# A change to a kernel

A Trainium2 kernel in raw Bass. Each change is traced through the code before it is run; then its result is given, and at the end why.

## The inputs

From the reference program:

~~~python
D_MODEL = 1024
BATCH = 1
SEQ = 1024
DEPTH = 1
DEC_BATCH = 8
DEC_SEQ = 8
PAST_LEN = 1024
PAGE_SIZE = 128
H_M = 4
DH_M = D_MODEL // 2 // H_M
W_M = H_M * DH_M
H_S = 8
DH_S = D_MODEL // 2 // H_S
W_S = H_S * DH_S
N_IN = 4 * W_M + 2 * H_M + 3 * W_S
MLSTM_CHUNK = 64
SB_QBLOCK = 128
SB_BIAS_INIT = -7.0
GATE_SOFTCAP = 15.0
PEER_HEADS = 8
PEER_NKEYS = 128
PEER_NEXPERTS = PEER_NKEYS * PEER_NKEYS
PEER_DKEY = 256
PEER_TOPK = 16
PEER_BLOCK = 128
EPS = 1e-6
kernel_name = 'hymba_mlstm_stickbreak_peer_step'
~~~

## The kernel

This version passes the check below. Parts that the changes do not touch are left out, as marked.

~~~python
from contextlib import ExitStack
import numpy as np
import concourse.bass as bass
from concourse import mybir
ALU = mybir.AluOpType
ACT = mybir.ActivationFunctionType
AX = mybir.AxisListType
F32 = mybir.dt.float32
BF16 = mybir.dt.bfloat16
I32 = mybir.dt.int32
U32 = mybir.dt.uint32
ds = bass.ds
P = 128
D = 1024
KD = D // P
SEQ = 1024
NT = SEQ // P
NB = 8
SQ = 8
NS = NB * SQ
PAST = 1024
PAGE = 128
NPG = PAST // PAGE
HM, DM = 4, 128
HS, DS = 8, 64
WM, WS = HM * DM, HS * DS
NIN = 4 * WM + 2 * HM + 3 * WS
TT = SEQ + NS
CAP = 15.0
EPS = 1e-6
HIDE = -1e30
PH, NK, DK, TK = 8, 128, 128, 16
NE = NK * NK
KX = PH * TK
HT = 32
D0, D1 = 4, 8
TD = (D1 - D0) * P
GATHER_TILES = [0, 1, 2, 3, NT]
# ... lines 39 to 44 stand in the diff
FAR = float(2 * NE)
STEPS, SOFT_STEP = 2 * PH + 1 + PH + PH // 2 + 1, 2 * PH + PH
EXP_LN = "natural_log_exp_and_others"
class Signal:
    def __init__(self, sem, per=1, ahead=0):
        self.sem, self.per, self.ahead = sem, per, ahead
    def at(self, k, n=None):
# ... lines 52 to 54 left out
def build(nc, io):
    ctx = ExitStack()
    with ctx:
        scopes = [(ctx, [])]
        def sem(name):
            scope, held = scopes[-1]
            held.append(scope.enter_context(nc.semaphore(name)))
            return held[-1]
        def pool_dma_sem(name):
            return ctx.enter_context(nc.semaphore(name))
# ... lines 65 to 88 left out
        mod_d = dram("mod_d", (1 + NB, 6 * D))
        mix_d = dram("mix_d", ((NT + 1) * P, 4 * WM))
        sq_d = dram("sq_d", ((NT + 1) * P, WS))
        x1_d = dram("x1_d", ((NT + 1) * P, D))
        shared = dict(nc=nc, pool_dma_sem=pool_dma_sem, io=io, sem=sem, signal=signal, reached=reached, prime=prime,
                      mod_d=mod_d, mix_d=mix_d, sq_d=sq_d, x1_d=x1_d)
        outer = ExitStack()
        with outer:
# ... lines 97 to 103 left out
            with nc.sbuf_tensor("w_in_sb", [P, KD, NIN], F32) as w_in_sb:
# ... lines 105 to 107 left out
            with nc.sbuf_tensor("cols", [P, NT + 1, P], F32) as cols, \
                 nc.sbuf_tensor("bm_rows", [HM, TT], F32) as bm_rows, \
                 nc.sbuf_tensor("carry_all", [P, HM, NT + NB], F32) as carry_all, \
                 nc.sbuf_tensor("w_out_sb", [P, KD, D], F32) as w_out:
# ... lines 112 to 114 left out
                with nc.sbuf_tensor("hcat_s", [P, D], F32) as hcat_s, \
                     nc.sbuf_tensor("past_K", [P, 2, NPG, WS], F32) as Kp, \
                     nc.sbuf_tensor("past_V", [P, 2, NPG, WS], F32) as Vp, \
                     nc.sbuf_tensor("past_rows", [P, NB * NPG], I32) as rows:
                    shared.update(hcat_s=hcat_s, Kp=Kp, Vp=Vp, rows=rows, past_v_in=pool_dma_sem("past_v_in"),
                                  past_k_in=[pool_dma_sem(f"past_k_in{n}") for n in range(4)])
                    phase(sample_mlstm, **shared)
                    phase(sample_attention, **shared)
# ... lines 123 to 130 stand in the diff
    NC_, CH = 6 * D // 512, 512
    NBUF = 3
    with ExitStack() as ctx:
        sb = lambda n, s, d=F32: ctx.enter_context(nc.sbuf_tensor(n, s, d))
        ps = lambda n, s, d=F32: ctx.enter_context(nc.psum_tensor(n, s, d))
        R = 1 + NB
# ... lines 137 to 166 left out
        def _(pool):
# ... lines 168 to 171 left out
            for n in range(NC_):
                if n >= 2:
                    pool.wait_ge(mod_added, n - 1)
                bias = io["b_ada"][0:1, n * CH:(n + 1) * CH].broadcast_to([R, CH])
# ... lines 176 to 230 left out
def load_rows(eng, dst, mod_d, col, sample):
    if sample:
        src = mod_d[1:1 + NB, col:col + D].unsqueeze(1).broadcast_to([NB, SQ, D])
    else:
        src = mod_d[0:1, col:col + D].broadcast_to([P, D])
    return eng.dma_start(dst, src)
def projection(nc, io, sem, signal, reached, prime, mod_d, mix_d, sq_d, ident, w_in_sb, w_in_loaded, gate_rows, **_):
    with ExitStack() as ctx:
        sb = lambda n, s, d=F32: ctx.enter_context(nc.sbuf_tensor(n, s, d))
        ps = lambda n, s, d=F32: ctx.enter_context(nc.psum_tensor(n, s, d))
        x = sb("x", [P, D])
        gain, shift = sb("gain", [P, D]), sb("shift", [P, D])
# ... lines 243 to 249 left out
        ssq, ssh = sb("ssq", [P, 1]), sb("ssh", [P, 2, HS])
        rstd, rsh = sb("rstd", [P, 1]), sb("rsh", [P, 2, HS])
# ... lines 252 to 258 left out
        consts_in, mods_in = sem("consts_in"), sem("mods_in")
        x_in, x_free = signal("x_in", 16), signal("x_free", 1, 1)
# ... lines 261 to 264 left out
        gate_a, gate_v, gate_t, gate_c = signal("gate_a", 2), signal("gate_v", 3), signal("gate_t"), signal("gate_c")
# ... lines 266 to 283 left out
            def load(k, sample):
                reached(sp, x_free, x_free.ago(k))
                if sample:
                    load_rows(sp, gain[0:NS, :], mod_d, D, True).then_inc(mods_in, 16)
                    load_rows(sp, shift[0:NS, :], mod_d, 0, True).then_inc(mods_in, 16)
                    sp.wait_ge(mods_in, 64)
                    sp.dma_start(x[0:NS, :], io["x_sample"].rearrange("b q d -> (b q) d")).then_inc(x_in.sem, 16)
                else:
                    sp.dma_start(x[:, :], io["x_prompt"][0, ds(k * P, P), :]).then_inc(x_in.sem, 16)
# ... lines 293 to 452 left out
def gates(nc, io, sem, signal, reached, ident, gate_rows, cols, bm_rows, carry_all, sel_head, **_):
    NCH = NT + NB
    with ExitStack() as ctx:
        sb = lambda n, s, d=F32: ctx.enter_context(nc.sbuf_tensor(n, s, d))
        ps = lambda n, s, d=F32: ctx.enter_context(nc.psum_tensor(n, s, d))
# ... lines 458 to 548 left out
    SLOTS = NT * HS
    with ExitStack() as ctx:
        sb = lambda n, s, d=F32: ctx.enter_context(nc.sbuf_tensor(n, s, d))
        ps = lambda n, s, d=F32: ctx.enter_context(nc.psum_tensor(n, s, d))
        gate_a = sb("gate_a_rows", [P, D])
# ... lines 554 to 556 left out
        after = sb("after", [P, P])
# ... lines 558 to 568 left out
        den, ssq, fac = sb("den", [P, 2, HM]), sb("m_ssq", [P, HM]), sb("fac", [P, HM])
# ... lines 570 to 602 left out
            def load(k):
                if k >= 1:
                    sp.wait_ge(mix_free, k)
                    sp.wait_ge(up_out, k)
                sp.dma_start(mx[:, :, :], mix_d[k * P:(k + 1) * P, :].rearrange("p (j n) -> p j n", j=4)).then_inc(mix_in, 16)
                sp.dma_start(v1[:, :, 0:DM], mix_d[k * P:(k + 1) * P, 2 * WM:3 * WM].rearrange("p (h n) -> p h n", h=HM)).then_inc(mix_in, 16)
# ... lines 609 to 962 left out
    at = bass.IndirectOffsetOnAxis(rows[:, g * 2 * NPG + n:g * 2 * NPG + n + 1], 0)
# ... lines 964 to 967 left out
        sb = lambda n, s, d=F32: ctx.enter_context(nc.sbuf_tensor(n, s, d))
# ... lines 969 to 983 left out
        den, ssq, fac, junk = sb("s_den", [NS, 2, HM]), sb("s_ssq", [NS, HM]), sb("s_fac", [NS, HM]), sb("s_junk", [NS, P])
        table, table_f = sb("s_table", [P, NB * NPG], I32), sb("s_table_f", [P, NB * NPG])
        lane, lane_f = sb("s_lane", [P, 1], I32), sb("s_lane_f", [P, 1])
        table_in, lane_set, rows_set = sem("s_table_in"), sem("s_lane_set"), sem("s_rows_set")
        psQ, psN, psE = ps("s_psQ", [P, 2 * HM, NS]), ps("s_psN", [P, NBH]), ps("s_psE", [P, 512])
# ... lines 989 to 1015 left out
            def keep(a, pattern, base, cm, fill):
                pool.affine_select(out=a, in_=a, compare_op=ALU.is_ge, fill=fill, base=base, pattern=pattern, channel_multiplier=cm)
                pool.drain()
# ... lines 1019 to 1176 left out
        sb = lambda n, s, d=F32: ctx.enter_context(nc.sbuf_tensor(n, s, d))
        ps = lambda n, s, d=F32: ctx.enter_context(nc.psum_tensor(n, s, d))
        gate_a = sb("a_gate", [NS, D])
# ... lines 1180 to 1191 left out
        bias = sb("a_bias", [P, 1])
# ... lines 1193 to 1227 left out
            def keep(a, pattern, base, cm, op=ALU.is_ge, fill=0.0):
                pool.affine_select(out=a, in_=a, compare_op=op, fill=fill, base=base, pattern=pattern, channel_multiplier=cm)
                pool.drain()
# ... lines 1231 to 1458 left out
        sb = lambda n, s, d=F32, new=sb: new(f"{name}_{n}", s, d)
# ... lines 1460 to 1464 left out
        self.found, self.found_i = sb("found", [P, KX]), sb("found_i", [P, KX], I32)
        self.gates, self.gsum = sb("gates", [P, PH, TK]), sb("gsum", [P, PH])
# ... lines 1467 to 1469 left out
def choose(dve, c, scores, scores_in, soft_v, soft_a, nth):
# ... lines 1471 to 1518 left out
    dve.tensor_reduce(c.gsum[:, :], c.gates[:, :, :], AX.X, ALU.add)
    dve.drain()
    dve.reciprocal(c.gsum[:, :], c.gsum[:, :])
    dve.drain()
# ... lines 1523 to 1545 stand in the diff
        ps = lambda n, s, d=F32: ctx.enter_context(nc.psum_tensor(n, s, d))
        ident = sb("r_ident", [P, P])
        hT_g = sb("hT_g", [P, KD, P])
        w_q = sb("w_query_sb", [P, 2, KD, 512])
        sub, sub_rows = sb("sub_keys_T", [P, 2, NK]), sb("sub_keys", [P, 2, NK])
        gain, shift = sb("r_gain", [P, D]), sb("r_shift", [P, D])
        xp, hf = sb("r_x", [P, 2, D]), sb("hf", [P, D])
        qT = sb("qT", [P, 2, 4, P])
        sc, sg = sb("scores", [P, 2, 2 * PH, NK]), sb("scores_g", [P, 2 * PH, NK])
        c = Choice(sb, "r")
        number, number_i = sb("number", [P, NK]), sb("number_i", [P, NK], I32)
        ab = sb("ab", [P, 2, KX])
        ssq, rstd = sb("r_ssq", [P, 1]), sb("r_rstd", [P, 1])
# ... lines 1559 to 1591 stand in the diff
                    sp.wait_ge(q_out, n - 1)
                sp.dma_start(w_q[:, n % 2, :, :], io["w_query"][0, :, n % NG * 512:(n % NG + 1) * 512].rearrange("(k p) n -> p k n", p=P)).then_inc(wq_in[n % 2], 16)
            def keep(d, quarter):
                q = d * (P // HT) + quarter
                sp.wait_ge(g_kept, d * (P // GT) + (quarter + 1) * HT // GT)
                sp.dma_start(G_d[q], gs[:, q % NS_, :, :]).then_inc(g_stored[q % NS_], 16)
            load(0)
            for n, name in enumerate(("sub_keys_a", "sub_keys_b")):
                sp.dma_start(sub_rows[:, n, :], io[name][0]).then_inc(sub_in, 16)
# ... lines 1601 to 1631 stand in the diff
        def _(pool):
            pool.iota(number_i[:, :], [[1, NK]], base=0, channel_multiplier=0)
            pool.iota(c.far_i[:, :], [[1, NC]], base=0, channel_multiplier=0)
            pool.memset(ident[:, :], 0.0)
            pool.drain()
            pool.affine_select(out=ident[:, :], in_=ident[:, :], compare_op=ALU.not_equal, fill=1.0, base=0,
# ... lines 1638 to 1643 stand in the diff
            pe.wait_ge(set_up, 1)
            pe.transpose(psT[:, 0:NK], sub_rows[:, 0, :], ident[:, :])
            pe.transpose(psT[:, NK:2 * NK], sub_rows[:, 1, :], ident[:, :]).then_inc(sub_t, 1)
            pe.wait_ge(sub_c, 1)
            def turn(i):
                pe.wait_ge(h_d, i + 1)
# ... lines 1650 to 1655 left out
            def queries(i, k, g):
# ... lines 1657 to 1661 left out
                if n >= 1:
                    pe.wait_ge(q_copied, n)
# ... lines 1664 to 1668 left out
            def score(i, g):
                n = NG * i + g
                pe.wait_ge(q_copied, n + 1)
                if n >= 1:
                    pe.wait_ge(sc_copied, n)
                for u in range(4):
# ... lines 1675 to 1681 stand in the diff
                pe.transpose(psT[:, P:2 * P], ab[:, 1, :], ident[:, :])
                pe.transpose(psT[:, 2 * P:3 * P], c.gates[:, :, :].rearrange("p h k -> p (h k)"), ident[:, :]).then_inc(made_t, 1)
            def spread(i):
                pe.wait_ge(oa_set, i + 1)
                pe.wait_ge(ob_set, i + 1)
                if i >= 2:
                    pe.wait_ge(g_kept, i - 1)
                for t in range(GT):
# ... lines 1690 to 1719 stand in the diff
                    act.wait_ge(q_out, NG * (before(k) + 1))
                act.activation(turned(k, slice(0, 4)), psT[:, 0:512].rearrange("p (j t) -> p j t", t=P)[:, :, 0:rows(k)], ACT.Copy).then_inc(hT_a, 1)
            def copy_queries(i, g):
                n = NG * i + g
# ... lines 1724 to 1737 stand in the diff
                for t in range(GT):
                    m = act.activation(oa[:, i % NO, t, :], oa[:, i % NO, t, :], ACT.Copy, scale=kT[:, d % 2, 2, n * GT + t:n * GT + t + 1])
                m.then_inc(oa_set, 1)
            def keep(i):
                q, t0 = i * GT // HT, i * GT % HT
                act.wait_ge(g_out, i + 1)
# ... lines 1744 to 1761 stand in the diff
                        if 2 <= at < 2 + NG:
# ... lines 1763 to 1795 stand in the diff
                dve.wait_ge(h_t, i + 1)
                if not is_dense(k) and nth_kept[k] >= 1:
                    dve.wait_ge(q_out, NG * (before(k) + 1))
                dve.tensor_copy(turned(k, slice(4, 8)), psT[:, 512:1024].rearrange("p (j t) -> p j t", t=P)[:, :, 0:rows(k)]).then_inc(hT_v, 1)
            def keep_picks(d):
                dve.wait_ge(made_t, d + 1)
                dve.tensor_copy(kT[:, d % 2, :, :], psT[:, 0:3 * P].rearrange("p (j t) -> p j t", t=P)).then_inc(kT_set, 1)
                dve.drain()
            def hot(i, d, n):
# ... lines 1805 to 1813 stand in the diff
                dve.tensor_scalar(ab[:, 0, :], ab[:, 1, :], ROUND, -ROUND, ALU.add, ALU.add)
                dve.drain()
# ... lines 1816 to 1838 stand in the diff
                    next(pieces, None)
# ... lines 1840 to 1857 stand in the diff
    FOLD, RIPE, KEEP, LOAD = PB, 2 * PB, 3 * PB, 4 * PB
    with ExitStack() as ctx:
        sb = lambda n, s, d=F32: ctx.enter_context(nc.sbuf_tensor(n, s, d))
        ps = lambda n, s, d=F32: ctx.enter_context(nc.psum_tensor(n, s, d))
# ... lines 1862 to 1866 left out
        g = sb("e_g", [P, 2, TD // HT, GA, HT])
        W = sb("e_W", [P, NW, TD])
        gate, gate_s = sb("e_gate", [P, D]), sb("e_gate_s", [NS, D])
        x1 = sb("e_x1", [P, D])
# ... lines 1871 to 1877 stand in the diff
        set_up = sem("e_setup")
# ... lines 1879 to 1881 left out
        pu_in, pv_in = [pool_dma_sem(f"pick_u_in{i}") for i in range(NGU)], [pool_dma_sem(f"pick_v_in{i}") for i in range(NGV)]
        xg_in, xr_in, fold_in, y_kept = pool_dma_sem("x_rows_in"), pool_dma_sem("x1_rows_in"), pool_dma_sem("fold_in"), pool_dma_sem("y_rows_kept")
        dotted, acted, spent, y_set = sem("dotted"), sem("acted"), sem("spent"), sem("y_set")
        sc_in = pool_dma_sem("sc_in")
        soft_v, soft_a, made = sem("e_soft_v"), sem("e_soft_a"), sem("e_made")
        block = ctx.enter_context(nc.Block())
        u_rows = io["expert_u"][0].rearrange("(a b) d -> a b d", b=P)
        v_rows = io["expert_v"][0].rearrange("(a b) d -> a b d", b=P)
        half_cols = lambda half: slice(half * 512, (half + 1) * 512)
        fin_x = lambda k: u[:, k, :] if k < NU else uT[:, 0, :, :].rearrange("p c e -> p (c e)")
        pace = lambda q: (first[q] - first[q - 1]) // STEPS
# ... lines 1893 to 1899 stand in the diff
            load_rows(sp, gate_s[:, :], mod_d, 5 * D, True).then_inc(gate_in, 16)
            load_rows(sp, gate[:, :], mod_d, 5 * D, False).then_inc(gate_in, 16)
# ... lines 1902 to 1918 left out
            sp.wait_ge(u_turned, 2 * NK)
            sp.wait_ge(h_out, NK)
            for k in range(ND):
                sp.dma_start(fin_x(k), x1_d[(D0 + k) * P:(D0 + k + 1) * P, :]).then_inc(x1_in, 16)
            for k in range(ND):
                sp.wait_ge(f_done, k + 1)
                sp.dma_start(io["y_prompt"][0, (D0 + k) * P:(D0 + k + 1) * P, :], fin_x(k)).then_inc(f_kept, 16)
            sp.wait_ge(f_kept, 16 * ND)
        @block.gpsimd
# ... lines 1928 to 1934 stand in the diff
            pool.affine_select(out=ident[:, :], in_=ident[:, :], compare_op=ALU.not_equal, fill=1.0, base=0,
# ... lines 1936 to 1972 stand in the diff
                pool.wait_ge(y_set, q + 1)
                if q == QS:
                    pool.dma_start(io["y_sample"].rearrange("b q d -> (b q) d"), x1[0:NS, :]).then_inc(y_kept, 16)
                else:
                    pool.dma_start(io["y_prompt"][0, tile * P:(tile + 1) * P, :], x1[:, :]).then_inc(y_kept, 16)
            def load_x(q):
# ... lines 1979 to 1981 left out
                pool.dma_start(x1[0:r, :], x1_d[tile * P:tile * P + r, :]).then_inc(xr_in, 16)
# ... lines 1983 to 2034 left out
        def _(act):
            act.preload_act_table_set("gelu_and_others")
            def keep(a, half):
                act.wait_ge(u_turned, 2 * a + half + 1)
                if a >= 2 and half == 0:
                    act.wait_ge(h_out, a - 1)
                act.activation(uT[:, a % 2, 4 * half:4 * half + 4, :], psU[:, half, :].rearrange("p (j e) -> p j e", e=P), ACT.Copy).then_inc(u_kept, 1)
# ... lines 2042 to 2044 left out
            def soften(q):
                act.wait_ge(soft_v, q)
                act.activation(c.gates[:, :, :], c.gates[:, :, :], ACT.Exp).then_inc(soft_a, 1)
            gelus, softs = 0, 0
            keep(0, 0)
            keep(0, 1)
            for a in range(NK):
                b, t = divmod(a, NBK)
                if a + 1 < NK:
                    keep(a + 1, 0)
                    keep(a + 1, 1)
                act.wait_ge(h_out, a + 1)
                if a >= NW:
                    act.wait_ge(y_out, UNITS * ((a - NW) // NBK + 1))
# ... lines 2059 to 2069 stand in the diff
            assert softs == len(soft_at)
        @block.vector
        def _(dve):
# ... lines 2073 to 2092 left out
            def choosing(q):
                scores_in = lambda u: dve.wait_ge(sc_in, 16 * q)
                return choose(dve, c, sc, scores_in, soft_v, soft_a, q - 1)
            def keep_choice(q):
                dve.tensor_copy(ids[:, q % 2, :], c.found_i[:, :])
                dve.tensor_copy(pick_gates[:, q % 2, :], c.gates[:, :, :].rearrange("p h k -> p (h k)"))
                dve.drain()
# ... lines 2100 to 2107 stand in the diff
                dve.tensor_tensor_reduce(junk[:, :], gu[:, i % NGU, :], xg[:, :], 1.0, 0.0, ALU.mult, ALU.add,
                                         dot[:, i // PB % 2, i % PB:i % PB + 1]).then_inc(dotted, 1)
            def spend_pick(i):
                q = job_of(i)
                j = i - first[q]
# ... lines 2113 to 2123 stand in the diff
                                             op0=ALU.mult, op1=ALU.add).then_inc(spent, 1)
                if q == QS + 1 and j == RIPE - 1:
                    dve.wait_ge(fold_in, 16)
                    rows_out(QS, slice(0, NS), acc[0:NS, QS % 2, :], gate_s)
# ... lines 2128 to 2187 left out
def kernel(**inputs):
# ... lines 2189 to 2191 left out
    arrays, io = {}, {}
    for name in _INS:
        a = np.ascontiguousarray(inputs[name])
        arrays[f"in_{name}"] = a
        io[name] = nc.dram_tensor(f"in_{name}", a.shape, mybir.dt.from_np(a.dtype), kind="ExternalInput").ap()
    for name, shape in _OUTS:
        io[name] = nc.dram_tensor(f"out_{name}", shape, F32, kind="ExternalOutput").ap()
# ... lines 2199 to 2201 left out
~~~

## The check

Each version is built for the chip and then run in the instruction-level simulator with its race detector on. The run must end, and the outputs must be finite and agree with the reference within bounds. A version can fail by a data race, a semaphore race, a deadlock, NaN or inf, wrong values, a read of memory that it has not written, or a refusal by the build. The simulator fills memory that was never written with NaN and refuses most reads of bytes that still belong to an earlier tile.

## Change 1, to the kernel above

~~~diff
--- before.py
+++ after.py
@@ -39,6 +39,7 @@
 JOB_TILES = [NT, 0, 1, 2, 3]
 hf_at = lambda k: GATHER_TILES.index(k) * P
 LOW = -3e38
+QR = 32
 ROW_N = [TK // (i + 1) for i in range(TK)]
 ROW_AT = [sum(ROW_N[:i]) for i in range(TK)]
 NC = sum(ROW_N)
@@ -123,8 +124,12 @@
         G_d = dram("G_d", (TD // HT, P, NK, HT))
         hf_d = dram("hf_d", (hf_at(NT) + NS, D))
         sc_d = dram("sc_d", (len(GATHER_TILES) - 1, P, 2 * PH, NK))
-        with nc.sbuf_tensor("XT", [P, KD, TD], F32) as XT,              nc.sbuf_tensor("ids", [P, 2, KX], I32) as ids,              nc.sbuf_tensor("pick_gates", [P, 2, KX], F32) as pick_gates:
-            shared.update(XT=XT, G_d=G_d, hf_d=hf_d, sc_d=sc_d, ids=ids, pick_gates=pick_gates)
+        with nc.sbuf_tensor("XT", [P, KD, TD], F32) as XT, \
+             nc.sbuf_tensor("ids", [P, 2, KX], I32) as ids, \
+             nc.sbuf_tensor("pick_gates", [P, 2, KX], F32) as pick_gates, \
+             nc.sbuf_tensor("x_rows", [P, D], F32) as xg, \
+             nc.sbuf_tensor("acc", [P, 2, D], F32) as acc:
+            shared.update(XT=XT, G_d=G_d, hf_d=hf_d, sc_d=sc_d, ids=ids, pick_gates=pick_gates, xg=xg, acc=acc)
             phase(routing, **shared)
             phase(apply, **shared)
 def modulation(nc, io, sem, pool_dma_sem, signal, reached, prime, mod_d, ident, w_in_sb, w_in_loaded, **_):
@@ -1523,23 +1528,26 @@
     dve.tensor_tensor(c.gates[:, :, :], c.gates[:, :, :], c.gsum[:, :].unsqueeze(2).broadcast_to([P, PH, TK]), ALU.mult)
     dve.drain()
     yield
-def routing(nc, io, sem, mod_d, x1_d, XT, G_d, hf_d, sc_d, ids, pick_gates, **_):
-    NG, GT, NS_, NO = 4, 8, 3, 3
+def routing(nc, io, sem, pool_dma_sem, mod_d, x1_d, XT, G_d, hf_d, sc_d, ids, pick_gates, xg, acc, **_):
+    NG, GT, NS_, NO, NR = 4, 8, 2, 3, 4
     ND = D1 - D0
     ROUND = 1.5 * 2.0 ** 23
     rows = lambda k: P if k < NT else NS
     is_dense = lambda k: D0 <= k < D1
-    rest = [k for k in range(NT + 1) if not is_dense(k)]
-    turns = {-1: [D0]}
-    for j in range(ND):
-        n = len(rest)
-        turns[j] = [D0 + j + 1] * (j + 1 < ND) + rest[j * n // ND:(j + 1) * n // ND]
-    turns[ND] = []
-    asked = [k for j in range(-1, ND + 1) for k in turns[j]]
+    rest = [k for k in range(NT) if not is_dense(k)]
+    turns = {-1: [NT], 0: [D0, rest[0]], 1: [D0 + 1, rest[1]], ND: rest[2:], ND + 1: []}
+    for j in range(2, ND):
+        turns[j] = [D0 + j]
+    chosen = [NT] + list(range(D0, D1))
+    asked = [k for j in range(-1, ND + 2) for k in turns[j]]
     SLOTS = 16
     begin = lambda j, r: r * SLOTS // max(len(turns[j]), 2)
     GS = GATHER_TILES
-    assert sorted(asked) == list(range(NT + 1)) and rest == GS and asked[-1] == NT == JOB_TILES[0]
+    assert sorted(asked) == list(range(NT + 1)) and asked[0] == NT == JOB_TILES[0]
+    def rows_by(j, s):
+        t = max((j - 1) * SLOTS + s, 0)
+        return min(2 * max(t - 1, 0), QR) + min(max(t - QR // 2 - 4, 0), QR)
+    GELU = QR // 2 + 3
     nth_kept = {k: n for n, k in enumerate([k for k in asked if not is_dense(k)])}
     with ExitStack() as ctx:
         sb = lambda n, s, d=F32: ctx.enter_context(nc.sbuf_tensor(n, s, d))
@@ -1559,33 +1567,33 @@
         kT = sb("kT", [P, 2, 3, P])
         oa, ob = sb("hot_a", [P, NO, GT, NK]), sb("hot_b", [P, NO, GT, NK])
         gs = sb("G_stage", [P, NS_, NK, HT])
+        row = sb("r_rows", [P, NR, D])
+        dot, wgt = sb("r_dot", [P, QR]), sb("r_w", [P, QR])
         psT, psQ, psS, psG = ps("r_psT", [P, D]), ps("r_psQ", [P, 512]), ps("r_psS", [P, 512]), ps("psG", [P, 2, GT, NK])
         mods_in, sub_in, set_up, sub_t, sub_c = sem("r_mods_in"), sem("sub_in"), sem("r_setup"), sem("sub_t"), sem("sub_c")
         x_in, x_free, wq_in = [sem(f"r_x_in{i}") for i in range(2)], sem("r_x_free"), [sem(f"wq_in{i}") for i in range(2)]
         ssq_d, rstd_d, h_d, h_t, hT_a, hT_v = (sem(f"r_{n}") for n in ("ssq_d", "rstd_d", "h_d", "h_t", "hT_a", "hT_v"))
         q_out, q_copied, sc_out, sc_copied = sem("q_out"), sem("q_copied"), sem("sc_out"), sem("sc_copied")
         soft_v, soft_a, made, made_t, kT_set = sem("soft_v"), sem("soft_a"), sem("made"), sem("made_t"), sem("kT_set")
-        hf_kept, sg_kept, halves_in = sem("hf_kept"), sem("sg_kept"), sem("halves_in")
+        hf_kept, sg_kept, halves_in = sem("hf_kept"), sem("sg_kept"), pool_dma_sem("halves_in")
+        hf_nt, xg_in, row_in = sem("hf_nt"), pool_dma_sem("r_xg_in"), [pool_dma_sem(f"r_row_in{i}") for i in range(NR)]
+        row_used, acted = sem("r_row_used"), sem("r_acted")
         oa_hot, oa_set, ob_set, g_out, g_kept = sem("oa_hot"), sem("oa_set"), sem("ob_set"), sem("g_out"), sem("g_kept")
         g_stored = [sem(f"g_stored{i}") for i in range(NS_)]
         block = ctx.enter_context(nc.Block())
         turned = lambda k, js: XT[:, js, (k - D0) * P:(k - D0 + 1) * P] if is_dense(k) else hT_g[:, js, 0:rows(k)]
-        scores = lambda k: sc[:, (k - D0) % 2] if is_dense(k) else sg
+        scores = lambda k: sc[:, (k - D0) % 2] if is_dense(k) else sc[:, 1] if k == NT else sg
         before = lambda k: max(asked.index(m) for m in GS if asked.index(m) < asked.index(k))
         def in_turn(j, s):
             return [(asked.index(k), k, s - begin(j, r)) for r, k in enumerate(turns[j])]
         @block.sync
         def _(sp):
-            load_rows(sp, gain[:, :], mod_d, 4 * D, False).then_inc(mods_in, 16)
-            load_rows(sp, shift[:, :], mod_d, 3 * D, False).then_inc(mods_in, 16)
+            load_rows(sp, gain[0:NS, :], mod_d, 4 * D, True).then_inc(mods_in, 16)
+            load_rows(sp, shift[0:NS, :], mod_d, 3 * D, True).then_inc(mods_in, 16)
             def load(i):
                 k = asked[i]
                 if i >= 2:
                     sp.wait_ge(x_free, i - 1)
-                if k == NT:
-                    sp.wait_ge(x_free, i)
-                    load_rows(sp, gain[0:NS, :], mod_d, 4 * D, True).then_inc(mods_in, 16)
-                    load_rows(sp, shift[0:NS, :], mod_d, 3 * D, True).then_inc(mods_in, 16)
                 sp.dma_start(xp[0:rows(k), i % 2, :], x1_d[k * P:k * P + rows(k), :]).then_inc(x_in[i % 2], 16)
             def load_query(n):
                 if n >= 2:
@@ -1601,31 +1609,28 @@
             load_query(0)
             load_query(1)
             load(1)
-            for j in range(-1, ND + 1):
+            sp.wait_ge(x_free, 1)
+            load_rows(sp, gain[:, :], mod_d, 4 * D, False).then_inc(mods_in, 16)
+            load_rows(sp, shift[:, :], mod_d, 3 * D, False).then_inc(mods_in, 16)
+            for j in range(-1, ND + 2):
                 for s in range(SLOTS):
                     for i, k, at in in_turn(j, s):
-                        if at == 0 and i + 2 < len(asked) and asked[i + 2] != NT:
+                        if at == 0 and i + 2 < len(asked):
                             load(i + 2)
-                        if at == 2 and i + 1 < len(asked) and asked[i + 1] == NT:
-                            load(i + 1)
                         if at == 1 and not is_dense(k):
                             sp.wait_ge(h_d, i + 1)
-                            sp.dma_start(hf_d[hf_at(k):hf_at(k) + rows(k), :], hf[0:rows(k), :]).then_inc(hf_kept, 16)
+                            sp.dma_start(hf_d[hf_at(k):hf_at(k) + rows(k), :], hf[0:rows(k), :]).then_inc(hf_nt if k == NT else hf_kept, 16)
                         if 2 <= at < 2 + NG and NG * i + at < NG * len(asked):
                             load_query(NG * i + at)
                         if at == 3 + NG and not is_dense(k) and k != NT:
                             sp.wait_ge(sc_copied, NG * (i + 1))
                             sp.dma_start(sc_d[GS.index(k), 0:rows(k), :, :], sg[0:rows(k), :, :]).then_inc(sg_kept, 16)
-                    if j >= 1 and s % 4 == 3 and s > 3:
-                        keep(j - 1, s // 4 - 1)
-                if j >= 1:
-                    keep(j - 1, P // HT - 1)
-            sp.wait_ge(hf_kept, 16 * len(GS))
+                    if j >= 2 and s % 4 == 3 and s > 3:
+                        keep(j - 2, s // 4 - 1)
+                if j >= 2:
+                    keep(j - 2, P // HT - 1)
+            sp.wait_ge(hf_kept, 16 * (len(GS) - 1))
             sp.wait_ge(sg_kept, 16 * (len(GS) - 1))
-            sp.wait_ge(made, ND + 1)
-            sp.dma_start(ids[NS:P, 0, 0:KX // 2], c.found_i[0:NS, KX // 2:KX]).then_inc(halves_in, 16)
-            sp.dma_start(pick_gates[NS:P, 0, 0:KX // 2], c.gates[0:NS, :, :].rearrange("p h k -> p (h k)")[:, KX // 2:KX]).then_inc(halves_in, 16)
-            sp.wait_ge(halves_in, 32)
             for i in range(NS_):
                 sp.wait_ge(g_stored[i], 16 * len(range(i, ND * P // HT, NS_)))
         @block.gpsimd
@@ -1638,6 +1643,18 @@
                                pattern=[[-1, P]], channel_multiplier=1)
             pool.drain()
             pool.sem_inc(set_up, 1)
+            pool.wait_ge(made, 1)
+            pool.dma_start(ids[NS:P, 0, 0:KX // 2], c.found_i[0:NS, KX // 2:KX]).then_inc(halves_in, 16)
+            pool.dma_start(pick_gates[NS:P, 0, 0:KX // 2], c.gates[0:NS, :, :].rearrange("p h k -> p (h k)")[:, KX // 2:KX]).then_inc(halves_in, 16)
+            pool.wait_ge(hf_nt, 16)
+            for half in range(2):
+                pool.dma_start(xg[half * NS:(half + 1) * NS, :], hf_d[hf_at(NT):hf_at(NT) + NS, :]).then_inc(xg_in, 16)
+            pool.wait_ge(halves_in, 32)
+            for n in range(2 * QR):
+                j, table = n % QR, io["expert_u" if n < QR else "expert_v"][0]
+                if n >= NR:
+                    pool.wait_ge(row_used, n - NR + 1)
+                pool.indirect_dma_start(row[:, n % NR, :], None, table, bass.IndirectOffsetOnAxis(ids[:, 0, j:j + 1], 0)).then_inc(row_in[n % NR], 16)
         @block.tensor
         def _(pe):
             pe.wait_ge(sub_in, 32)
@@ -1675,7 +1692,7 @@
                     m = pe.matmul(psS[:, u * P:(u + 1) * P], qT[:, n % 2, u, :], sub[:, u % 2, :], start=True, stop=True)
                 m.then_inc(sc_out, 1)
             def turn_picks(d, last):
-                pe.wait_ge(made, d + 1)
+                pe.wait_ge(made, d + 2)
                 pe.wait_ge(hT_a, last)
                 pe.wait_ge(hT_v, last)
                 pe.transpose(psT[:, 0:P], ab[:, 0, :], ident[:, :])
@@ -1690,30 +1707,31 @@
                     m = pe.matmul(psG[:, i % 2, t, :], ob[:, i % NO, t, :], oa[:, i % NO, t, :], start=True, stop=True)
                 m.then_inc(g_out, 1)
             done = 0
-            for j in range(-1, ND + 1):
+            for j in range(-1, ND + 2):
                 for s in range(SLOTS):
-                    if s == 0 and j >= 1:
-                        turn_picks(j - 1, done)
+                    if s == 0 and j >= 2:
+                        turn_picks(j - 2, done)
                     for i, k, at in in_turn(j, s):
                         if at == 1:
-                            if j >= 1:
-                                pe.wait_ge(kT_set, j)
+                            if j >= 2:
+                                pe.wait_ge(kT_set, j - 1)
                             turn(i)
                             done = i + 1
                         if 2 <= at < 2 + NG:
                             queries(i, k, at - 2)
                         if 3 <= at < 3 + NG:
                             score(i, at - 3)
-                    if j >= 1:
-                        spread((j - 1) * SLOTS + s)
+                    if j >= 2:
+                        spread((j - 2) * SLOTS + s)
         @block.scalar
         def _(act):
             act.preload_act_table_set(EXP_LN)
             def norm(i):
                 act.wait_ge(ssq_d, i + 1)
-                act.activation(rstd[:, :], ssq[:, :], ACT.Ln, scale=1.0 / D, bias=EPS)
+                r = rows(asked[i])
+                act.activation(rstd[0:r, :], ssq[0:r, :], ACT.Ln, scale=1.0 / D, bias=EPS)
                 act.drain()
-                act.activation(rstd[:, :], rstd[:, :], ACT.Exp, scale=-0.5).then_inc(rstd_d, 1)
+                act.activation(rstd[0:r, :], rstd[0:r, :], ACT.Exp, scale=-0.5).then_inc(rstd_d, 1)
             def keep_turned(i, k):
                 act.wait_ge(h_t, i + 1)
                 if not is_dense(k) and nth_kept[k] >= 1:
@@ -1724,14 +1742,15 @@
                 act.wait_ge(q_out, n + 1)
                 if n >= 2:
                     act.wait_ge(sc_out, n - 1)
-                act.activation(qT[:, n % 2, :, :], psQ[:, :].rearrange("p (j t) -> p j t", t=P), ACT.Copy).then_inc(q_copied, 1)
+                r = rows(asked[i])
+                act.activation(qT[:, n % 2, :, 0:r], psQ[:, :].rearrange("p (j t) -> p j t", t=P)[:, :, 0:r], ACT.Copy).then_inc(q_copied, 1)
             def copy_scores(i, k, g):
                 n = NG * i + g
                 act.wait_ge(sc_out, n + 1)
-                if g == 0 and is_dense(k) and k - D0 >= 2:
-                    act.wait_ge(made, k - D0 - 1)
-                if g == 0 and not is_dense(k) and nth_kept[k] >= 1:
-                    act.wait_ge(sg_kept, 16 * nth_kept[k])
+                if g == 0 and is_dense(k) and k - D0 >= 1:
+                    act.wait_ge(made, k - D0)
+                if g == 0 and not is_dense(k) and nth_kept[k] >= 2:
+                    act.wait_ge(sg_kept, 16 * (nth_kept[k] - 1))
                 act.activation(scores(k)[:, 4 * g:4 * g + 4, :], psS[:, :].rearrange("p (j t) -> p j t", t=P), ACT.Copy).then_inc(sc_copied, 1)
             def gate_a(i, d, n):
                 act.wait_ge(oa_hot, i + 1)
@@ -1744,18 +1763,24 @@
                 if t0 == 0 and q >= NS_:
                     act.wait_ge(g_stored[q % NS_], 16 * (q // NS_))
                 act.activation(gs[:, q % NS_, :, t0:t0 + GT], psG[:, i % 2, :, :].rearrange("p t a -> p a t"), ACT.Copy).then_inc(g_kept, 1)
-            for j in range(-1, ND + 1):
+            for j in range(-1, ND + 2):
                 for s in range(SLOTS):
                     if 0 <= j <= ND and s == 13:
                         act.wait_ge(soft_v, j + 1)
                         act.activation(c.gates[:, :, :], c.gates[:, :, :], ACT.Exp).then_inc(soft_a, 1)
+                    if (j - 1) * SLOTS + s == GELU:
+                        act.wait_ge(row_used, QR)
+                        act.preload_act_table_set("gelu_and_others")
+                        act.activation(dot[:, :], dot[:, :], ACT.Gelu).then_inc(acted, 1)
+                        act.preload_act_table_set(EXP_LN)
                     for i, k, at in in_turn(j, s):
                         if at == 0:
                             norm(i)
-                    if j >= 1:
-                        gate_a((j - 1) * SLOTS + s, j - 1, s)
+                    if j >= 2:
+                        if j <= ND:
+                            gate_a((j - 2) * SLOTS + s, j - 2, s)
                         if s >= 1:
-                            keep((j - 1) * SLOTS + s - 1)
+                            keep((j - 2) * SLOTS + s - 1)
                     for i, k, at in in_turn(j, s):
                         if at == 1:
                             keep_turned(i, k)
@@ -1763,33 +1788,37 @@
                             copy_queries(i, at - 2)
                         if 3 <= at < 3 + NG:
                             copy_scores(i, k, at - 3)
-                if j >= 1:
-                    keep(j * SLOTS - 1)
+                if j >= 2:
+                    keep((j - 1) * SLOTS - 1)
         @block.vector
         def _(dve):
+            dve.memset(hf[NS:P, :], 0.0)
+            dve.memset(qT[:, :, :, NS:P], 0.0)
+            dve.drain()
             dve.wait_ge(sub_t, 1)
             dve.tensor_copy(sub[:, :, :], psT[:, 0:2 * NK].rearrange("p (a n) -> p a n", a=2)).then_inc(sub_c, 1)
             dve.tensor_copy(number[:, :], number_i[:, :])
             choose_start(dve, c)
             def norm_sum(i, k):
-                if i == 0:
-                    dve.wait_ge(mods_in, 32)
-                if k == NT:
-                    dve.wait_ge(mods_in, 64)
                 dve.wait_ge(x_in[i % 2], 16 * (i // 2 + 1))
                 if i >= 1:
                     dve.wait_ge(h_t, i)
-                    kept_before = sum(not is_dense(m) for m in asked[:i])
+                    dve.wait_ge(hf_nt, 16)
+                    kept_before = sum(not is_dense(m) for m in asked[1:i])
                     if kept_before:
                         dve.wait_ge(hf_kept, 16 * kept_before)
-                dve.tensor_tensor_reduce(hf[:, :], xp[:, i % 2, :], xp[:, i % 2, :], 1.0, 0.0, ALU.mult, ALU.add, ssq[:, :]).then_inc(ssq_d, 1)
+                r = rows(k)
+                dve.tensor_tensor_reduce(hf[0:r, :], xp[0:r, i % 2, :], xp[0:r, i % 2, :], 1.0, 0.0, ALU.mult, ALU.add, ssq[0:r, :]).then_inc(ssq_d, 1)
                 dve.drain()
             def norm_scale(i):
+                if i <= 1:
+                    dve.wait_ge(mods_in, 32 * (i + 1))
                 dve.wait_ge(rstd_d, i + 1)
                 dve.drain()
-                dve.scalar_tensor_tensor(out=hf[:, :], in0=xp[:, i % 2, :], scalar=rstd[:, 0:1], in1=gain[:, :], op0=ALU.mult, op1=ALU.mult)
-                dve.drain()
-                dve.tensor_tensor(hf[:, :], hf[:, :], shift[:, :], ALU.add).then_inc(h_d, 1)
+                r = rows(asked[i])
+                dve.scalar_tensor_tensor(out=hf[0:r, :], in0=xp[0:r, i % 2, :], scalar=rstd[0:r, 0:1], in1=gain[0:r, :], op0=ALU.mult, op1=ALU.mult)
+                dve.drain()
+                dve.tensor_tensor(hf[0:r, :], hf[0:r, :], shift[0:r, :], ALU.add).then_inc(h_d, 1)
                 dve.drain()
                 dve.sem_inc(x_free, 1)
             def keep_turned(i, k):
@@ -1805,9 +1834,17 @@
                 at = slice(n * GT, (n + 1) * GT)
                 if i >= NO:
                     dve.wait_ge(g_out, i - NO + 1)
-                for which, o, done in ((0, oa, oa_hot), (1, ob, ob_set)):
-                    dve.tensor_tensor(o[:, i % NO, :, :], number[:, :].unsqueeze(1).broadcast_to([P, GT, NK]),
-                                      kT[:, d % 2, which, at].unsqueeze(2).broadcast_to([P, GT, NK]), ALU.is_equal).then_inc(done, 1)
+                if d == ND - 1:
+                    for t in range(GT):
+                        col = n * GT + t
+                        m = dve.tensor_scalar(oa[:, i % NO, t, :], number[:, :], kT[:, d % 2, 0, col:col + 1], kT[:, d % 2, 2, col:col + 1],
+                                              ALU.is_equal, ALU.mult)
+                    m.then_inc(oa_set, 1)
+                else:
+                    dve.tensor_tensor(oa[:, i % NO, :, :], number[:, :].unsqueeze(1).broadcast_to([P, GT, NK]),
+                                      kT[:, d % 2, 0, at].unsqueeze(2).broadcast_to([P, GT, NK]), ALU.is_equal).then_inc(oa_hot, 1)
+                dve.tensor_tensor(ob[:, i % NO, :, :], number[:, :].unsqueeze(1).broadcast_to([P, GT, NK]),
+                                  kT[:, d % 2, 1, at].unsqueeze(2).broadcast_to([P, GT, NK]), ALU.is_equal).then_inc(ob_set, 1)
             def split():
                 dve.tensor_scalar(ab[:, 1, :], c.found[:, :], (NK - 1) / 2.0, 1.0 / NK, ALU.subtract, ALU.mult)
                 dve.drain()
@@ -1816,23 +1853,40 @@
                 dve.scalar_tensor_tensor(out=ab[:, 1, :], in0=ab[:, 0, :], scalar=-float(NK), in1=c.found[:, :], op0=ALU.mult, op1=ALU.add)
                 dve.drain()
                 dve.sem_inc(made, 1)
-            for j in range(-1, ND + 1):
+            def use_row(n):
+                dve.wait_ge(row_in[n % NR], 16 * (n // NR + 1))
+                if n == 0:
+                    dve.wait_ge(xg_in, 32)
+                if n == QR:
+                    dve.wait_ge(acted, 1)
+                    dve.tensor_tensor(wgt[:, :], dot[:, :], pick_gates[:, 0, 0:QR], ALU.mult)
+                dve.drain()
+                j, r = n % QR, row[:, n % NR, :]
+                if n < QR:
+                    m = dve.tensor_tensor_reduce(acc[:, 1, :], r, xg[:, :], 1.0, 0.0, ALU.mult, ALU.add, dot[:, j:j + 1])
+                elif j == 0:
+                    m = dve.tensor_scalar(acc[:, 0, :], r, wgt[:, 0:1], None, ALU.mult)
+                else:
+                    m = dve.scalar_tensor_tensor(out=acc[:, 0, :], in0=r, scalar=wgt[:, j:j + 1], in1=acc[:, 0, :], op0=ALU.mult, op1=ALU.add)
+                m.then_inc(row_used, 1)
+            used = 0
+            for j in range(-1, ND + 2):
                 if 0 <= j <= ND:
-                    k = D0 + j if j < ND else NT
+                    k = chosen[j]
                     first = NG * asked.index(k)
                     scores_in = lambda u: dve.wait_ge(sc_copied, first + u // 4 + 1)
                     pieces = choose(dve, c, scores(k), scores_in, soft_v, soft_a, j)
                 else:
                     pieces = iter(())
                 for s in range(SLOTS):
-                    if s == 0 and j >= 1:
-                        keep_picks(j - 1)
+                    if s == 0 and j >= 2:
+                        keep_picks(j - 2)
                     for i, k, at in in_turn(j, s):
                         if at == 0:
                             norm_sum(i, k)
                     next(pieces, None)
-                    if j >= 1:
-                        hot((j - 1) * SLOTS + s, j - 1, s)
+                    if j >= 2:
+                        hot((j - 2) * SLOTS + s, j - 2, s)
                     for i, k, at in in_turn(j, s):
                         if at == 0:
                             norm_scale(i)
@@ -1840,18 +1894,25 @@
                     for i, k, at in in_turn(j, s):
                         if at == 1:
                             keep_turned(i, k)
-                if 0 <= j < ND:
+                    while used < rows_by(j, s):
+                        use_row(used)
+                        used += 1
+                if j == 0:
+                    dve.tensor_copy(ids[0:NS, 0, 0:KX // 2], c.found_i[0:NS, 0:KX // 2])
+                    dve.tensor_copy(pick_gates[0:NS, 0, 0:KX // 2], c.gates[0:NS, :, :].rearrange("p h k -> p (h k)")[:, 0:KX // 2])
+                    dve.drain()
+                    dve.sem_inc(made, 1)
+                elif j <= ND and j >= 1:
                     split()
-            dve.tensor_copy(ids[0:NS, 0, 0:KX // 2], c.found_i[0:NS, 0:KX // 2])
-            dve.tensor_copy(pick_gates[0:NS, 0, 0:KX // 2], c.gates[0:NS, :, :].rearrange("p h k -> p (h k)")[:, 0:KX // 2]).then_inc(made, 1)
-def apply(nc, io, sem, pool_dma_sem, mod_d, x1_d, XT, G_d, hf_d, sc_d, ids, pick_gates, **_):
+def apply(nc, io, sem, pool_dma_sem, mod_d, x1_d, XT, G_d, hf_d, sc_d, ids, pick_gates, xg, acc, **_):
     NBK, NU, NW, NY, GA = 8, 3, 9, 4, 4
     ND = D1 - D0
     NBLK = NK // NBK
     UNITS = 2 * ND
     NGU, NGV, PB, LAG = 5, 4, 8, 12
-    jobs = [(k, KX if k < NT else KX // 2) for k in JOB_TILES]
+    jobs = [(k, KX if k < NT else KX // 2 - QR) for k in JOB_TILES]
     QS = 0
+    column = lambda q, j: j + QR if q == QS else j
     PICKS = sum(n for _, n in jobs)
     first = [sum(n for _, n in jobs[:q]) for q in range(len(jobs))]
     job_of = lambda i: max(q for q in range(len(jobs)) if first[q] <= i)
@@ -1871,7 +1932,6 @@
         sc = sb("e_scores", [P, 2 * PH, NK])
         c = Choice(sb, "e")
         gu, gv = sb("pick_u", [P, NGU, D]), sb("pick_v", [P, NGV, D])
-        xg, acc = sb("x_rows", [P, D]), sb("acc", [P, 2, D])
         junk = sb("e_junk", [P, D], BF16)
         dot, wgt = sb("pick_dot", [P, 2, PB]), sb("pick_w", [P, 2, PB])
         psU, psH, psY = ps("psU", [P, 2, 512]), [ps(f"psH{i}", [P, 512]) for i in range(2)], [ps(f"psY{i}", [P, 512]) for i in range(NY)]
@@ -1893,7 +1953,7 @@
         piece_at = {first[q - 1] + n * pace(q): (q, n) for q in range(1, len(jobs)) for n in range(STEPS)}
         soft_at = [i for i, (q, n) in piece_at.items() if n == SOFT_STEP]
         beside = lambda units: units * 2
-        by_tiles = lambda tiles: tiles * 5 // 2
+        by_tiles = lambda tiles: tiles * 9 // 4
         picks_by = lambda a: min(by_tiles(a + 1) + beside(UNITS * (max(a - 1, 0) // NBK)), PICKS)
         @block.sync
         def _(sp):
@@ -1928,7 +1988,6 @@
         def _(pool):
             def load_scores(q):
                 pool.dma_start(sc[:, :, :], sc_d[GATHER_TILES.index(jobs[q][0])]).then_inc(sc_in, 16)
-            load_scores(1)
             pool.iota(c.far_i[:, :], [[1, NC]], base=0, channel_multiplier=0)
             pool.memset(ident[:, :], 0.0)
             pool.drain()
@@ -1936,37 +1995,33 @@
                                pattern=[[-1, P]], channel_multiplier=1)
             pool.drain()
             pool.sem_inc(set_up, 1)
+            load_scores(1)
             def fetch_u(i):
                 q = job_of(i)
                 tile, j = jobs[q][0], i - first[q]
-                if j == 0:
-                    if q >= 1:
-                        pool.wait_ge(made, q)
-                        if q + 1 < len(jobs):
-                            load_scores(q + 1)
-                        pool.wait_ge(dotted, i)
-                    if q == QS:
-                        for half in range(2):
-                            pool.dma_start(xg[half * NS:(half + 1) * NS, :], hf_d[hf_at(NT):hf_at(NT) + NS, :]).then_inc(xg_in, 16)
-                    else:
-                        pool.dma_start(xg[:, :], hf_d[hf_at(tile):hf_at(tile) + P, :]).then_inc(xg_in, 16)
+                if j == 0 and q >= 1:
+                    pool.wait_ge(made, q)
+                    if q + 1 < len(jobs):
+                        load_scores(q + 1)
+                    pool.wait_ge(dotted, i)
+                    pool.dma_start(xg[:, :], hf_d[hf_at(tile):hf_at(tile) + P, :]).then_inc(xg_in, 16)
                 if i >= NGU:
                     pool.wait_ge(dotted, i - NGU + 1)
                 pool.indirect_dma_start(gu[:, i % NGU, :], None, io["expert_u"][0],
-                                        bass.IndirectOffsetOnAxis(ids[:, q % 2, j:j + 1], 0)).then_inc(pu_in[i % NGU], 16)
+                                        bass.IndirectOffsetOnAxis(ids[:, q % 2, column(q, j):column(q, j) + 1], 0)).then_inc(pu_in[i % NGU], 16)
             def fetch_v(i):
                 q = job_of(i)
                 j = i - first[q]
                 if i >= NGV:
                     pool.wait_ge(spent, i - NGV + 1)
                 pool.indirect_dma_start(gv[:, i % NGV, :], None, io["expert_v"][0],
-                                        bass.IndirectOffsetOnAxis(ids[:, q % 2, j:j + 1], 0)).then_inc(pv_in[i % NGV], 16)
+                                        bass.IndirectOffsetOnAxis(ids[:, q % 2, column(q, j):column(q, j) + 1], 0)).then_inc(pv_in[i % NGV], 16)
                 if q == QS + 1 and j == FOLD:
                     pool.wait_ge(spent, first[q])
                     pool.dma_start(acc[0:NS, QS % 2, :], acc[NS:P, QS % 2, :], accum_op=ALU.add).then_inc(fold_in, 16)
                 if q >= 1 and j == KEEP:
                     keep(q - 1)
-                if j == LOAD:
+                if j == (0 if q == QS else LOAD):
                     load_x(q)
             def keep(q):
                 tile = jobs[q][0]
@@ -2059,11 +2114,11 @@
                 act.activation(W[:, a % NW, :], psH[a % 2][:, :], ACT.Gelu).then_inc(h_act, 1)
                 done = picks_by(a) if not (t == 0 and b >= 1) else min(by_tiles(a + 1) + beside(UNITS * b), PICKS)
                 while (gelus + 1) * PB <= done:
+                    if softs < len(soft_at) and soft_at[softs] < (gelus + 1) * PB:
+                        softs += 1
+                        soften(softs)
                     pick_gelu(gelus)
                     gelus += 1
-                    if softs < len(soft_at) and soft_at[softs] < gelus * PB:
-                        softs += 1
-                        soften(softs)
             while gelus < PICKS // PB:
                 pick_gelu(gelus)
                 gelus += 1
@@ -2100,8 +2155,8 @@
                 dve.sem_inc(made, 1)
             def dot_pick(i):
                 q = job_of(i)
-                if i == first[q]:
-                    dve.wait_ge(xg_in, 16 * (q + 2))
+                if i == first[q] and q >= 1:
+                    dve.wait_ge(xg_in, 16 * q)
                 dve.wait_ge(pu_in[i % NGU], 16 * (i // NGU + 1))
                 if i <= LAG:
                     dve.drain()
@@ -2113,11 +2168,11 @@
                 m, o = divmod(i, PB)
                 if o == 0:
                     dve.wait_ge(acted, m + 1)
-                    dve.tensor_tensor(wgt[:, m % 2, :], dot[:, m % 2, :], pick_gates[:, q % 2, j:j + PB], ALU.mult)
+                    dve.tensor_tensor(wgt[:, m % 2, :], dot[:, m % 2, :], pick_gates[:, q % 2, column(q, j):column(q, j) + PB], ALU.mult)
                 dve.wait_ge(pv_in[i % NGV], 16 * (i // NGV + 1))
                 dve.drain()
                 sums_q = acc[:, q % 2, :]
-                if i == first[q]:
+                if i == first[q] and q != QS:
                     dve.tensor_scalar(sums_q, gv[:, i % NGV, :], wgt[:, m % 2, o:o + 1], None, ALU.mult).then_inc(spent, 1)
                 else:
                     dve.scalar_tensor_tensor(out=sums_q, in0=gv[:, i % NGV, :], scalar=wgt[:, m % 2, o:o + 1], in1=sums_q,
~~~

### Trace

1. Hunks in order.
- QR = 32.
- `xg` and `acc` move to the scope around `routing` and `apply`.
- `routing`: new `turns`, `chosen`, `rows_by`, GELU; NS_ 3→2.
- New buffers `row` [P,4,D], `dot`, `wgt`; semaphores `hf_nt`, `r_xg_in`, four `r_row_in`, `r_row_used`, `r_acted`; NT scores in `sc[:,1]`.
- sync: sample gain/shift first, prompt rows later; halves DMAs removed.
- gpsimd: halves, `xg`, 64 gathers.
- PE/ACT/DVE: pick stages one turn later; partial rows for NT; a GELU; a fused `hot` for the last tile; `use_row`.
- `apply`: job 0 has 32 picks, `column`, `by_tiles`, `soften` before `pick_gelu`.

2. Schedule. `rest` = [0,1,2,3]; turns are -1:[8], 0:[4,0], 1:[5,1], 2:[6], 3:[7], 4:[2,3], 5:[]. `asked` = [8,4,0,5,1,6,7,2,3], sorted 0..8, first NT: both assertions hold. `chosen` = [8,4,5,6,7] at j=0..4, each scored one turn earlier.

3. Are unwritten rows read now that NT is first? `hf[NS:P]` and `qT[:, :, :, NS:P]` are memset and drained before `ssq_d`; `norm`, `norm_sum` and `norm_scale` use 0:r; `copy_queries` reads psQ only in 0:r. The score matmul takes all of qT, so rows 64..127 of `sc[:,1]` become 0, finite. The bodies of `turn` and `queries` are not printed in full. ACT's later full write of qT follows `ssq_d`, which follows the memset.

4. Gain reload. The second pair is issued after `sp.wait_ge(x_free, 1)`, which comes after `norm_scale(0)` waited 32 and drained. `dve.wait_ge(mods_in, 32 * (i + 1))` asks 32 then 64, each a full total, so no other increment can meet it. `norm_sum` does not read gain.

5. hf reuse. `norm_sum(i>=1)` waits `h_t` i, `hf_nt` 16 and 16 per kept tile in `asked[1:i]`. Each store finishes before hf is rewritten, so `hf_kept` has one DMA in flight.

6. Score slots. NT uses slot 1; tile 5 (slot 1) waits made>=1; tile 6 (slot 0) made>=2; tile 7 made>=3. made is 1 after j=0 and j+1 after each split, so each wait names the slot's previous reader. For sg, tile 0 waits nothing, tile 1 waits 16, tile 2 waits 32, tile 3 waits 48: these match the stores.

7. Does DVE overwrite `c.found_i` or `c.gates` while the pool DMAs of the halves read them? No direct `halves_in` wait stands on DVE. At j=1, s=2, t=2, `rows_by` gives 2, so `use_row(0)` waits `row_in[0]` 16; that gather is issued after `pool.wait_ge(halves_in, 32)`. Exposed are therefore only the choose pieces of slots 0..2. With 30 steps over 16 slots, about two per slot, these are at most the first six of 2*PH = 16 per-half steps; the softmax step is number 24. Most of `choose` is left out, but the step layout puts found and gates after step 16. The order rests on `use_row(0)`.

8. Gathers. Pool n>=4 waits `row_used` n-3; DVE waits `row_in[n%4]` at 16*(n//4+1). One DMA is in flight per semaphore. The Trainium skill's DMA page warns against two in-flight DMAs sharing a semaphore with an intermediate wait; `xg_in` and `halves_in` are awaited only at the full 32. `xg` is read from hf_d after `hf_nt` 16. Middle row n=32: `use_row` waits `acted`, forms `wgt`, drains. Last row 63 falls at t=52, before t=79.

9. GELU deadlock? ACT at j=2, s=3 waits `row_used` 32; DVE uses row 31 at t=17 (j=2, s=1), and row 32 at t=21 (s=5). DVE needs nothing later from ACT in between. The table set goes to gelu and back to EXP_LN before the next norm or Exp.

10. oa_set has two producers: could DVE's increment for i=48 satisfy `spread(47)` in place of ACT's? DVE reaches `hot(48)` only after `keep_picks(3)`, which waits made_t 4; PE issues that transpose after `spread(47)` has passed its wait for 48. ACT's `if j <= ND` stops at i=47. Closed. The two pointer scalars of the fused op are both fp32 [P,1] columns of kT, so they share a dtype.

11. Picks and staging. turn_picks(d) waits made d+2; d=3 at j=5 needs 5, given by j=4's split. PE's `kT_set` wait j-1 equals d+1. With NS_=2, local quarter 2 starts in `keep` at s=9 and needs quarter 0, stored by sync at s=7; quarter 0 of the next tile needs quarter 2, stored at s=15. Sync's earlier waits need only ACT slots up to 14.

12. Space in `routing`. Visible bytes per partition: outer 16384+1024+1024+4096+8192 = 30720. Inside, 512+4096+32768+2048+8192+8192+4096+4096+24576+2048+3072+24576+32768+16384+256 = 167680, plus 8. That is 198408 of about 212992, leaving 14584 for `Choice`, of which 1568 are printed and the rest is left out. With NC = 50, candidates cost 1600 each, so it plausibly fits, but the total cannot be formed. PSUM is unchanged at 8 banks.

13. `apply`. jobs are 32 + 4*128 = 544; `column` shifts job 0 to 32..63, all written (ids columns 0..63, both halves). `acc[:,0]` carries the partial sum, and `q != QS` avoids the overwrite; junk goes to `acc[:,1]`, which job 1 starts afresh. `xg` for job 0 is already loaded; job 1 waits dotted 32, and DVE waits `xg_in` 16*q. load_x(0) moves to j=0 since j=32 no longer exists.

14. pace(1) = 32//30 = 1, so all 30 pieces fall at picks 0..29, the softmax at 24. Would gelu 3 (dotted 32) block against a choose waiting for `soft_a`? `soften` now comes before `pick_gelu(3)`, as 24 < 32. DVE at pick 24 spends pick 12, needing gelu 1 only. The next is 128: before gelu 16, with gelus 0..15 done. All four are reached: at a=127 `done` is 288+240 = 528 > 392, so the assertion holds. The second fetch job waits made 1, given near pick 29.

15. Weighing: no fault follows from the printed lines. The riskiest new access is the pool's DMA read of `c.found_i` and `c.gates` beside DVE's next choose, closed by `dve.wait_ge(row_in[n % NR], ...)` in `use_row(0)`, given the step layout. Left over are the unseen size of `Choice` and the unseen body of `choose`. The forecast is a pass.

Verdict before the run: it passes the check (chance of passing: 73 in 100).

### Result

The version passed the check. It also gave the right result on a Trainium2 chip.

## Why change 1 passed

A near version deadlocked:

~~~text
DeadlockException: Deadlock detected!
simulate(): machine quiescent with 41 timeline(s) still parked — deadlock:
  core 0 I-13536: parked on SemWait { wait: SyncWait { sync_type: semaphore, id: 188, ant_name: Some("e_y_out"), wait_mode: sem_ge_imm, wait_value: Some(16), wait_reg: None }, receive_overhead_ns: 0 }
  core 0 I-14420: parked on SemWait { wait: SyncWait { sync_type: semaphore, id: 169, ant_name: Some("dotted"), wait_mode: sem_ge_imm, wait_value: Some(61), wait_reg: None }, receive_overhead_ns: 8 }
[cut]
~~~

From that version to this one:

~~~diff
--- before.py
+++ after.py
@@ -2022,5 +2022,5 @@
                 if q >= 1 and j == KEEP:
                     keep(q - 1)
-                if j == LOAD:
+                if j == (0 if q == QS else LOAD):
                     load_x(q)
             def keep(q):
~~~

The pass depends on job 0 still loading its x1 rows. `jobs` now gives job 0 `KX // 2 - QR` = 64 - 32 = 32 picks, so `j` runs 0 to 31, while `LOAD` is `4 * PB` = 32. The line `if j == (0 if q == QS else LOAD):` makes `load_x(0)` happen at pick 0; the prompt jobs have 128 picks and still reach 32.

The near version kept `if j == LOAD:`, so `load_x(0)` was never issued. Job 0's `rows_out` runs in `spend_pick` at `q == QS + 1 and j == RIPE - 1`, which is pick 32 + 15 = 47. It likely waits there for `xr_in`; that wait is left out. With `LAG` 12, the Vector engine has then dotted picks 0 to 59, so `dotted` stands at 60. The message shows a wait for 61, which fits `pool.wait_ge(dotted, i - NGU + 1)` at i = 65. The wait for `e_y_out` 16 fits the sync engine's `sp.wait_ge(y_out, UNITS * b)`, 8 * 2, and is likely downstream.

The rule comes from the code: an action keyed to a pick index must lie inside the job's pick count.

The trace in hindsight. The forecast was right. Step 13 decides it: "load_x(0) moves to j=0 since j=32 no longer exists". It gives the true reason but does not follow the stall at pick 47, and step 15 ranks another access as riskiest. Recounted and holding: 198408 bytes, row 31 at t=17, row 63 at t=52, softmax picks 24 and 128, 528 > 392.

Step 7 rested on the unseen body of `choose`, and step 12 on the unseen size of `Choice`. The pass settles both for this check: the space sufficed and no race was reported. The chip run also gave the right result.

To carry over. When a change shortens a job's loop, compare every action keyed to a fixed index in that loop with the new trip count. Here 32 picks never reach `j == LOAD` with `LOAD` = 32.
